# FFN activation conversion: the corner-sum subtractions moved to GpSimd and the per-pair step schedule retimed

A Trainium2 kernel in Tile, reviewed for correctness before it was run.

## The reference

~~~python
import math
import jax, jax.numpy as jnp
from jax import lax
import numpy as np
D_MODEL = 2048
BATCH = 1
SEQ = 256
DEPTH = 2
N_A_LAYERS = DEPTH // 2
N_B_LAYERS = DEPTH - N_A_LAYERS
MEM_LEN = 256
MEM_HEADS = 4
MEM_HEAD_DIM = 128
MEM_WIDTH = MEM_HEADS * MEM_HEAD_DIM
MIX_WIDTH = D_MODEL
POOL_WIDTH = MIX_WIDTH - MEM_WIDTH
POOL_WINDOWS = (2, 4, 8, 16)
N_POOL_GROUPS = len(POOL_WINDOWS)
POOL_GROUP = POOL_WIDTH // N_POOL_GROUPS
DIFF_HEAD_DIM = 64
DIFF_V_DIM = 2 * DIFF_HEAD_DIM
DIFF_HEADS = POOL_WIDTH // DIFF_V_DIM
DIFF_QK_WIDTH = DIFF_HEADS * DIFF_HEAD_DIM
DIFF_V_WIDTH = DIFF_HEADS * DIFF_V_DIM
KV_WIDTH = 2 * DIFF_QK_WIDTH + DIFF_V_WIDTH
ROPE_THETA = 500000.0
ROPE_DIM = DIFF_HEAD_DIM // 4
D_FF = 4 * D_MODEL
Q_BLOCK = 128
EPS = 1e-6
NEG_INF = -1e30
kernel_name = 'yoco_pool_diffattn_memory_hybrid'
def rms_norm(x, g):
    xf = x.astype(jnp.float32)
    y = xf * lax.rsqrt(jnp.mean(xf * xf, axis=-1, keepdims=True) + EPS)
    return (y * g.astype(jnp.float32)).astype(x.dtype)
def rope_tables(seq):
    pos = jnp.arange(seq, dtype=jnp.float32)
    inv = ROPE_THETA ** (-(jnp.arange(ROPE_DIM // 2, dtype=jnp.float32) * 2.0) / ROPE_DIM)
    ang = pos[:, None] * inv[None, :]
    return jnp.cos(ang), jnp.sin(ang)
def partial_rope(t, cos, sin):
    half = ROPE_DIM // 2
    c = cos[None, :, None, :].astype(t.dtype)
    s = sin[None, :, None, :].astype(t.dtype)
    r1, r2, rest = t[..., :half], t[..., half:ROPE_DIM], t[..., ROPE_DIM:]
    return jnp.concatenate([r1 * c - r2 * s, r1 * s + r2 * c, rest], axis=-1)
def causal_multiscale_pool(u):
    B, S, _ = u.shape
    groups = u.astype(jnp.float32).reshape(B, S, N_POOL_GROUPS, POOL_GROUP)
    csum = jnp.cumsum(groups, axis=1)
    t = jnp.arange(S)
    outs = []
    for g, w in enumerate(POOL_WINDOWS):
        cg = csum[:, :, g]
        lag = jnp.pad(cg, ((0, 0), (w, 0), (0, 0)))[:, :S]
        count = jnp.minimum(t + 1, w).astype(jnp.float32)[None, :, None]
        outs.append((cg - lag) / count)
    mean = jnp.stack(outs, axis=2)
    return (mean - groups).astype(u.dtype)
def memory_cross_attention(q, mem, mem_norm_g, w_mem_kv, mq_g, mk_g):
    B, S, _ = q.shape
    M = mem.shape[1]
    mkv = rms_norm(mem, mem_norm_g) @ w_mem_kv
    k = mkv[..., :MEM_WIDTH].reshape(B, M, MEM_HEADS, MEM_HEAD_DIM)
    v = mkv[..., MEM_WIDTH:].reshape(B, M, MEM_HEADS, MEM_HEAD_DIM)
    q = rms_norm(q.reshape(B, S, MEM_HEADS, MEM_HEAD_DIM), mq_g)
    k = rms_norm(k, mk_g)
    s = jnp.einsum('bqhd,bkhd->bhqk', q, k).astype(jnp.float32) * (MEM_HEAD_DIM ** -0.5)
    p = jax.nn.softmax(s, axis=-1).astype(v.dtype)
    o = jnp.einsum('bhqk,bkhd->bqhd', p, v)
    return o.reshape(B, S, MEM_WIDTH)
def differential_attention(q1, q2, k1, k2, v, lam):
    B, S, H, dk = q1.shape
    dv = v.shape[-1]
    nb = S // Q_BLOCK
    scale = dk ** -0.5
    key_pos = jnp.arange(S)
    def blockify(t):
        return t.reshape(B, nb, Q_BLOCK, H, dk).transpose(1, 0, 2, 3, 4)
    def one_block(args):
        q1b, q2b, start = args
        q_pos = start + jnp.arange(Q_BLOCK)
        mask = key_pos[None, :] <= q_pos[:, None]
        def probs(qb, k):
            s = jnp.einsum('bqhd,bkhd->bhqk', qb, k).astype(jnp.float32) * scale
            return jax.nn.softmax(jnp.where(mask, s, NEG_INF), axis=-1)
        a = probs(q1b, k1) - lam * probs(q2b, k2)
        return jnp.einsum('bhqk,bkhd->bqhd', a.astype(v.dtype), v)
    starts = jnp.arange(nb) * Q_BLOCK
    out = lax.map(one_block, (blockify(q1), blockify(q2), starts))
    return out.transpose(1, 0, 2, 3, 4).reshape(B, S, H, dv)
def shared_kv(x, kv_norm, w_kv, k_norm, cos, sin):
    B, S, _ = x.shape
    kv = rms_norm(x, kv_norm) @ w_kv
    k1 = kv[..., :DIFF_QK_WIDTH].reshape(B, S, DIFF_HEADS, DIFF_HEAD_DIM)
    k2 = kv[..., DIFF_QK_WIDTH:2 * DIFF_QK_WIDTH].reshape(B, S, DIFF_HEADS, DIFF_HEAD_DIM)
    v = kv[..., 2 * DIFF_QK_WIDTH:].reshape(B, S, DIFF_HEADS, DIFF_V_DIM)
    k1 = partial_rope(rms_norm(k1, k_norm), cos, sin)
    k2 = partial_rope(rms_norm(k2, k_norm), cos, sin)
    return k1, k2, v
def squared_relu_mlp(h, w1, w2):
    z = jax.nn.relu(h @ w1)
    return (z * z) @ w2
def setup_inputs(seed: int = 0) -> dict:
    key = jax.random.key(seed)
    ks = jax.random.split(key, 20)
    f32 = jnp.float32
    def nrm(k, shape, scale):
        return jax.random.normal(k, shape, f32) * scale
    def gain(k, shape, noise=0.02):
        return 1.0 + noise * jax.random.normal(k, shape, f32)
    return {
        'x': nrm(ks[0], (BATCH, SEQ, D_MODEL), 1.0),
        'mem': nrm(ks[1], (BATCH, MEM_LEN, D_MODEL), 1.0),
        'mix_norm': gain(ks[2], (DEPTH, D_MODEL)),
        'w_in': nrm(ks[3], (DEPTH, D_MODEL, MIX_WIDTH), D_MODEL ** -0.5),
        'w_out': nrm(ks[4], (DEPTH, MIX_WIDTH, D_MODEL), 0.5 * MIX_WIDTH ** -0.5),
        'mem_norm': gain(ks[5], (DEPTH, D_MODEL)),
        'w_mem_kv': nrm(ks[6], (DEPTH, D_MODEL, 2 * MEM_WIDTH), D_MODEL ** -0.5),
        'mem_q_norm': gain(ks[7], (DEPTH, MEM_HEAD_DIM)),
        'mem_k_norm': gain(ks[8], (DEPTH, MEM_HEAD_DIM)),
        'ffn_norm': gain(ks[9], (DEPTH, D_MODEL)),
        'w_ff1': nrm(ks[10], (DEPTH, D_MODEL, D_FF), D_MODEL ** -0.5),
        'w_ff2': nrm(ks[11], (DEPTH, D_FF, D_MODEL), 0.5 * D_FF ** -0.5),
        'pool_w': nrm(ks[12], (N_A_LAYERS, N_POOL_GROUPS, POOL_GROUP, POOL_GROUP), POOL_GROUP ** -0.5),
        'pool_scale': gain(ks[13], (N_A_LAYERS, POOL_WIDTH), 0.1),
        'kv_norm': gain(ks[14], (D_MODEL,)),
        'w_kv': nrm(ks[15], (D_MODEL, KV_WIDTH), D_MODEL ** -0.5),
        'k_norm': gain(ks[16], (DIFF_HEAD_DIM,)),
        'q_norm': gain(ks[17], (N_B_LAYERS, DIFF_HEAD_DIM)),
        'diff_lambda': nrm(ks[18], (N_B_LAYERS, 4, DIFF_HEAD_DIM), 0.1),
        'subln_norm': gain(ks[19], (N_B_LAYERS, DIFF_V_DIM)),
    }
def reference(x, mem, mix_norm, w_in, w_out, mem_norm, w_mem_kv, mem_q_norm, mem_k_norm,
              ffn_norm, w_ff1, w_ff2, pool_w, pool_scale, kv_norm, w_kv, k_norm, q_norm,
              diff_lambda, subln_norm):
    B, S, _ = x.shape
    cos, sin = rope_tables(S)
    sk1 = sk2 = sv = None
    for i in range(DEPTH):
        if i == N_A_LAYERS:
            sk1, sk2, sv = shared_kv(x, kv_norm, w_kv, k_norm, cos, sin)
        u = rms_norm(x, mix_norm[i]) @ w_in[i]
        if i < N_A_LAYERS:
            a = i
            pooled = causal_multiscale_pool(u[..., :POOL_WIDTH])
            token_out = jnp.einsum('bsgc,gcd->bsgd', pooled, pool_w[a]).reshape(B, S, POOL_WIDTH) * pool_scale[a]
            mem_q = u[..., POOL_WIDTH:]
        else:
            b = i - N_A_LAYERS
            lam_init = 0.8 - 0.6 * math.exp(-0.3 * i)
            q1 = u[..., :DIFF_QK_WIDTH].reshape(B, S, DIFF_HEADS, DIFF_HEAD_DIM)
            q2 = u[..., DIFF_QK_WIDTH:2 * DIFF_QK_WIDTH].reshape(B, S, DIFF_HEADS, DIFF_HEAD_DIM)
            q1 = partial_rope(rms_norm(q1, q_norm[b]), cos, sin)
            q2 = partial_rope(rms_norm(q2, q_norm[b]), cos, sin)
            lq = diff_lambda[b].astype(jnp.float32)
            lam = jnp.exp(jnp.sum(lq[0] * lq[1])) - jnp.exp(jnp.sum(lq[2] * lq[3])) + lam_init
            o = differential_attention(q1, q2, sk1, sk2, sv, lam)
            token_out = (rms_norm(o, subln_norm[b]) * (1.0 - lam_init)).reshape(B, S, DIFF_V_WIDTH)
            mem_q = u[..., 2 * DIFF_QK_WIDTH:]
        mem_out = memory_cross_attention(mem_q, mem, mem_norm[i], w_mem_kv[i], mem_q_norm[i], mem_k_norm[i])
        x = x + jnp.concatenate([token_out, mem_out], axis=-1) @ w_out[i]
        x = x + squared_relu_mlp(rms_norm(x, ffn_norm[i]), w_ff1[i], w_ff2[i])
    return x
_drawn_inputs = setup_inputs
def setup_inputs(seed=0):
    import zlib
    import numpy as np
    out = dict(_drawn_inputs(seed))
    spreads = {}
    factors = {'mix_norm': 6.318,
     'mem_norm': 8.0,
     'mem_q_norm': 8.0,
     'mem_k_norm': 8.0,
     'ffn_norm': 3.539,
     'kv_norm': 8.0,
     'k_norm': 8.0,
     'q_norm': 8.0,
     'subln_norm': 8.0}
    for name, (base, spread) in spreads.items():
        noise = np.random.default_rng([zlib.crc32(name.encode()), seed]).standard_normal(out[name].shape)
        drawn = base * np.exp(spread * noise) if base else spread * noise
        out[name] = __import__('jax').numpy.asarray(drawn.astype(out[name].dtype))
    for name, factor in factors.items():
        out[name] = (out[name] * factor).astype(out[name].dtype)
    return out
~~~

## The kernel before

This version passed the check below.

Parts that the change does not touch are left out, as marked.

~~~python
import math
from contextlib import ExitStack
import numpy as np
import concourse.bass as bass
import concourse.tile as tile
from concourse import mybir
from concourse._compat import with_exitstack
F32 = mybir.dt.float32
F32R = mybir.dt.float32r
BF16 = mybir.dt.bfloat16
AF = mybir.ActivationFunctionType
ALU = mybir.AluOpType
AX = mybir.AxisListType
PSUM = bass.MemoryType.PSUM
P = 128
T = 256
NK = 16
HEADS = 12
EPS = 1e-6
LAM_INIT = 0.8 - 0.6 * math.exp(-0.3)
NH = 725
NBLK = 5800
SLOTS, AHEAD, LOADS, KOFF, RAWS = 6, 3, 3, 2, 4
LAG = 4
CN = 0.5 ** (1.0 / 3.0)
LNC = math.log(CN)
G_MIX, G_MEM, G_FFN, G_KV = 0, 32, 64, 96
G_PS, G_MQ, G_MK, G_QN, G_KN, G_SUB = 112, 124, 126, 128, 129, 130
G_QR, G_KR = 131, 163
NPAR = 195
C_ID, C_MASK, C_COS, C_SIN, C_INV = 0, 128, 256, 288, 320
NCST = 336
NLAM = 256
WIN = (2, 4, 8, 16)
# ... lines 35 to 80 left out
class Feed:
    def __init__(self, tc, wst, wpool, rows, plan, dry):
# ... lines 83 to 93 left out
        if not dry:
            self.hi = wpool.tile([P, SLOTS * 512], F32R, name="hi_ring")
            self.lo = wpool.tile([P, SLOTS * 512], F32R, name="lo_ring")
            self.busy = [False] * (SLOTS + 4)
            self.at = 0
    def load(self, upto):
        while self.lp < min(upto, len(self.plan.loads)):
# ... lines 101 to 103 left out
            if r[0] == "N":
                n = min(1024, (self.plan.npos - 8 * r[1]) * P)
                t = self.wpool.tile([P, 1024], F32, tag="raw", bufs=RAWS, name=f"raw{h}")
            else:
                self.turn += 1
                c = self.turn % (3 + len(self.more))
                if c > 2:
                    pool, tag = self.more[c - 3]
                    self.lent[r] = tag
                    t = pool.tile([P, 1024], F32, tag=tag, name=f"slab{h}")
                else:
                    t = self.rows.tile([P, 1024], F32, tag="rows", bufs=3, name=f"slab{h}")
# ... lines 116 to 120 left out
            if r[0] == "S" and r[2] == 0:
                self.nc.gpsimd.dma_start(
                    t[:, 512:1024], self.wst[other, :, 512:1024], accum_op=ALU.add
                )
# ... lines 125 to 140 left out
    def _split(self, job, src, n):
        a = self._slots(n)
        if a is None:
            return False
        if a < SLOTS:
            hi, lo = self.hi[:, a * 512 : (a + n) * 512], self.lo[:, a * 512 : (a + n) * 512]
        else:
            which, c = divmod((a - SLOTS) * 512, 1024)
            hi, lo = (self.extra[which][:, b + c : b + c + n * 512] for b in (0, 1024))
        cast = self.nc.scalar.copy(hi, src)
        if self.pp < 2 or job[0] == "S" and job[2] == 0:
            self.tc.keep_in_program_order(cast)
        self.nc.vector.tensor_sub(lo, src, hi.bitcast(F32))
        self.split[job] = (hi, lo, range(a, a + n))
        return True
    def _prepare(self, p):
        sub, add = self.nc.vector.tensor_sub, self.nc.vector.tensor_add
        self.load(self.plan.need[p] + 1 + LOADS)
        if p[0] == "R":
            if not self._split(p, self.raw[("N", p[1])], 2):
                return False
            del self.raw[("N", p[1])]
            return True
        if p[0] == "N":
            r = ("N", p[1] // 2)
            c = p[1] % 2 * 512
            if not self._split(p, self.raw[r][:, c : c + 512], 1):
                return False
            if c:
                del self.raw[r]
            return True
        ra, rb = self.raw[("S", p[1], 0)], self.raw[("S", p[1], 1)]
        t = ra[:, 0:512]
        if p[0] == "K":
            return True
        src, n = ((ra, 2), (t, 1), (rb, 2), (rb, 2))[p[2]]
        if not self._split(p, src, n):
            return False
        if p[2] == 0:
            sub(t, t, ra[:, 512:1024])
        if p[2] == 2:
            two = rb.rearrange("p (a c) -> p a c", a=2)
            add(two, t.unsqueeze(1).to_broadcast([P, 2, 512]), two)
        if p[2] == 3:
            for r in (("S", p[1], 0), ("S", p[1], 1)):
                del self.raw[r]
                self.lent.pop(r, None)
        return True
    def fill(self, job):
        i = self.plan.where[job]
        while self.pp < min(i + 1 + self.ahead, len(self.plan.prep)):
            if not self._prepare(self.plan.prep[self.pp]):
                assert self.pp > i
                break
            self.pp += 1
    def free(self, job):
        for i in self.split.pop(job)[2]:
            self.busy[i] = False
    def skip(self, what):
        if self.dry:
            self.plan.entries.append(what)
        self.pos += what[4]
    def quad(self, what):
        job = ("N", self.pos // 4)
        if self.dry:
            self.plan.entries.append(what)
            if self.pos % 4 == 0:
                self.plan.jobs.append(job)
                if self.rows_whole:
                    self.plan.whole.add(self.pos // 8)
            return Nothing(), Nothing()
        if self.pos // 8 in self.plan.whole:
            job = ("R", self.pos // 8)
            if self.pos % 8 == 0:
                self.fill(job)
            c = self.pos // 4 % 2 * 512
            return tuple(x[:, c : c + 512] for x in self.split[job][:2])
        if self.pos % 4 == 0:
            self.fill(job)
        return self.split[job][:2]
    def block(self, what):
        hi, lo = self.quad(what)
        s = slice(self.pos % 4 * P, self.pos % 4 * P + P)
        return hi[:, s], lo[:, s]
    def used(self, n=1):
        self.pos += n
        if self.dry:
            self.plan.npos = self.pos
        elif (self.pos - 1) // 8 in self.plan.whole:
            if self.pos % 8 == 0:
                self.free(("R", self.pos // 8 - 1))
        elif self.pos % 4 == 0:
            self.free(("N", self.pos // 4 - 1))
    def slab(self, rows):
        if self.dry:
            self.plan.slabs.append(rows)
        self.slab_no += 1
        return self.slab_no - 1
    def job(self, n, j):
        job = ("S", n, j)
        if self.dry:
            self.plan.jobs.append(job)
            return Nothing(), Nothing()
        self.fill(job)
        return self.split[job][:2]
    def job_used(self, n, j):
        if not self.dry:
            self.free(("S", n, j))
STEPS = (1, 2, 3, 4, 6, 7, 8, 10)
NB = 26
PHASES = (
    ("A", 0, 2), ("B", 0, 6), ("A", 2, 11), ("B", 6, 16), ("A", 11, 21), ("B", 16, 26), ("A", 21, 32)
)
GENTLE = (1, 2, 5, 6)
LAST = len(PHASES) - 1
def ffn_plan(tiles):
    ready = {}
    for t, what in enumerate(tiles):
        if what[0] == "f" and what[1] % 2:
            ready[what[1] // 2] = t + LAG
    jobs = [(p, i, j) for p, (_, a, b) in enumerate(PHASES) for i in range(a, b) for j in range(4)]
    items = []
    turns = {}
    phase = since = 0
    for t, what in enumerate(tiles):
        room = 2 if phase == 0 or phase in GENTLE and since < 2 else 4
        since += 1
        first = len(items)
        while jobs and room and ready[jobs[0][1]] <= t and jobs[0][0] == phase:
            items.append(("s", *jobs.pop(0)))
            room -= 1
            if not jobs or jobs[0][0] != phase:
                items.append(("end", phase))
                if PHASES[phase][2] == NB:
                    turns = {61 + h: h for h in range(4)}
                phase += 1
                since = 0
                break
        if t in turns:
            assert len(items) - first > 2
            items.insert(first + 1, ("turn", turns[t]))
        items.append(what)
    assert not jobs
    return items
class Halves:
    def __init__(self, parts, n=NK // 2):
        self.parts = parts
        self.n = n
    def __getitem__(self, key):
        p, k, *rest = key
        n = self.n
        if isinstance(k, slice):
            h = k.start // n
            k = slice(k.start - n * h, k.stop - n * h)
        else:
            h, k = divmod(k, n)
        return self.parts[h][(p, k, *rest)]
@with_exitstack
def trunk(ctx: ExitStack, tc: tile.TileContext, *args):
    plan = Plan()
    none = Nothing()
    program(none, none, plan, True, *[none] * len(args))
    plan.close()
    program(ctx, tc, plan, False, *args)
    return plan.order
def program(ctx, tc, plan, dry, xT, memT, par, lam, cst, wst, yT):
    nc = tc.nc
    cp = ctx.enter_context(tc.tile_pool(name="cp", bufs=1))
    sp = ctx.enter_context(tc.tile_pool(name="sp", bufs=1))
    wp = ctx.enter_context(tc.tile_pool(name="wp", bufs=1))
    tp = ctx.enter_context(tc.tile_pool(name="tp", bufs=1))
    vp = ctx.enter_context(tc.tile_pool(name="vp", bufs=1))
    pp = ctx.enter_context(tc.tile_pool(name="pp", bufs=1, space=PSUM))
    dp = ctx.enter_context(tc.tile_pool(name="dp", bufs=1, space=bass.MemoryType.DRAM))
    nc.scalar.preload_act_table_set("natural_log_exp_and_others")
    feed = Feed(tc, wst, wp, tp, plan, dry)
    acc = {}
    pend = {}
    now = [0]
    def at(d, fn, rank=0):
        pend.setdefault(now[0] + d, []).append((rank, fn))
    def tick():
        now[0] += 1
        for _, fn in sorted(pend.pop(now[0], []), key=lambda r: r[0]):
            fn()
    def flush():
        while pend:
            tick()
    def vt(name):
        return vp.tile([P, T], F32, tag="v", bufs=6, name=name)
    def bk(tag, name, shape=(P, 512)):
        return pp.tile(list(shape), F32, tag=tag, bufs=1, name=name)
    turnm = [0]
    def mmt(name):
        turnm[0] += 1
        return bk(f"m{(turnm[0] - 1) % 3}", name)
    def stt(out, a, s, b, op0, op1, **kw):
        nc.vector.scalar_tensor_tensor(out=out, in0=a, scalar=s, in1=b, op0=op0, op1=op1, **kw)
    param = cp.tile([P, NPAR], F32, name="param")
    const = cp.tile([P, NCST - P], F32, name="const")
    def in_halves(name):
        return Halves(
            [sp.tile([P, NK // 2, 512], F32R, tag=f"S2{i}", name=f"{name}{i}") for i in "ab"]
        )
    memraw = sp.tile([P, NK, T], F32, tag="S1", name="memraw")
    def resid_part(i, name):
        if i == "a":
            both = sp.tile([P, 8, T], F32, tag="resida", name=name)
            return [both[:, 0:4, :], both[:, 4:8, :]]
        return [sp.tile([P, 4, T], F32, tag=f"resid{i}", name=name)]
    resid = Halves([x for i in "acd" for x in resid_part(i, f"resid{i}")], 4)
    gmem = cp.tile([P, NK], F32, name="gmem")
    nc.scalar.dma_start(gmem, par[:, G_MEM : G_MEM + NK])
# ... lines 354 to 372 left out
    ones_d = cp.tile([P, P], F32, name="ones_d")
    ones_h = cp.tile([P, 2], F32, name="ones_h")
    eps = cp.tile([P, 1], F32, name="eps")
    lnc = cp.tile([P, 1], F32, name="lnc")
    nc.vector.memset(ones_d, 1.0 / 2048)
    ones_r = cp.tile([P, P], F32R, name="ones_r")
    nc.vector.tensor_copy(ones_r, ones_d)
    nc.vector.memset(eps, EPS)
    nc.vector.memset(lnc, LNC)
    nc.gpsimd.memset(ones_h, 1.0 / 128)
    warm = pp.tile([P, P], F32, tag="st", bufs=1, name="warm")
    for _ in range(9):
# ... lines 385 to 397 left out
    def rough(lns, n):
        w = [cp.tile([P, 16], F32, tag="w8", bufs=8, name="rc")[:, :n] for _ in range(2)]
# ... lines 400 to 403 left out
    def rsqrt_cols(out, v, h=None):
        n = v.shape[-1]
        if h is None:
            h = rough([(slice(0, n), v, {})], n)
        w = [cp.tile([P, 16], F32, tag="w8", bufs=8, name="rc")[:, :n] for _ in range(2)]
# ... lines 409 to 411 left out
    def stat(name):
        return pp.tile([P, T], F32, tag="st", bufs=1, name=name)
# ... lines 414 to 446 left out
    def wide_step(ps, what, xs, k, i=None, w_first=False):
        i = k if i is None else i
        hi, lo = feed.quad(what)
        xh, xl = ([xs[:, k, o + t * P : o + t * P + P] for t in range(2)] for o in (0, T))
# ... lines 451 to 477 left out
    def rstd_from(name):
        st = stat("st_" + name)
        parts = tp.tile([P, 2, T], F32R, tag="rowsq", bufs=1, name="parts")
# ... lines 481 to 483 left out
        r = vp.tile([P, T], F32, tag="r_" + name, name="r_" + name)
        rsqrt(r, st)
        return r
    def columns(name):
# ... lines 488 to 493 left out
        v = cp.tile([P, 2], F32, tag="m2", bufs=12, name="cv")
        nc.vector.tensor_scalar_add(v, st[:, 0:4].rearrange("p (a b) -> p a b", b=2)[:, :, 0], EPS)
        col = cp.tile([P, 2], F32, tag="c_" + name, name="c_" + name)
        rsqrt_cols(col, v)
        col2 = cp.tile([P, 2], F32, tag="d_" + name, name="d_" + name)
        nc.vector.tensor_mul(col2, col, col)
        return col, col2
    def key_rows(ps, cols, d):
        n = 512 // d
        raw = tp.tile([P, 2, 512], F32, tag="rows", bufs=3, name="krow")
        v = vp.tile([P, 2, n], F32, tag="w16", bufs=6, name="kv")
        for t in range(2):
            nc.scalar.activation(raw[:, t, :], ps[t], AF.Copy, scale=cols[0][:, t : t + 1])
            sq = tp.tile([P, 512], F32, tag="rowsq", bufs=1, name="ksq")
# ... lines 508 to 513 left out
        y = vp.tile([P, 2 * n], F32, tag="w16", bufs=6, name="ky")
        rsqrt_cols(y, v)
        for t in range(2):
            rows = raw[:, t, :].rearrange("p (h d) -> p h d", d=d)
            yb = y[:, t * n : t * n + n].unsqueeze(2).to_broadcast([P, n, d])
            nc.vector.tensor_mul(rows, rows, yb)
        return raw
    def query_rows(ps, cols, d):
        raw = tp.tile([P, 2, 512], F32, tag="rows", bufs=3, name="qrow")
        n = 512 // d
        v = vp.tile([P, 2 * n], F32, tag="w16", bufs=6, name="qv")
        for t in range(2):
            nc.scalar.copy(raw[:, t, :], ps[t])
            sq = tp.tile([P, 512], F32, tag="rowsq", bufs=1, name="qsq")
# ... lines 528 to 537 left out
    def query_scale(v, cols):
        n = v.shape[-1] // 2
        y = vp.tile([P, 2 * n], F32, tag="y16", bufs=3, name="qy")
# ... lines 541 to 546 left out
    def rope(raw, tabs):
        rows = raw.rearrange("p t (h d) -> p t h d", d=64)
        c, s = (x.rearrange("p (t d) -> p t d", t=2).unsqueeze(2) for x in tabs)
        a = cp.tile([P, 2, 8, 16], F32, tag="rope_a", bufs=1, name="ra")
        b = vp.tile([P, 2, 8, 16], F32, tag="rope_b", bufs=1, name="rb")
        nc.vector.tensor_mul(a, rows[:, :, :, 0:16], c.to_broadcast([P, 2, 8, 16]))
        nc.vector.tensor_mul(
            b[:, :, :, 0:8], rows[:, :, :, 8:16], s[:, :, :, 0:8].to_broadcast([P, 2, 8, 8])
        )
        nc.vector.tensor_mul(
            b[:, :, :, 8:16], rows[:, :, :, 0:8], s[:, :, :, 8:16].to_broadcast([P, 2, 8, 8])
        )
        nc.vector.tensor_add(rows[:, :, :, 0:16], a, b)
    def rope_tables(g, name):
        tabs = []
        for i, c in enumerate((C_COS, C_SIN)):
            t = cp.tile([P, 32], F32, name=f"{name}{i}")
            gb = param[:, g + 16 * i : g + 16 * i + 16].unsqueeze(1).to_broadcast([P, 2, 16])
            nc.vector.tensor_mul(
                t.rearrange("p (a b) -> p a b", a=2),
# ... lines 567 to 587 left out
    def mem_query(src, gq, cols):
        q = [vp.tile([P, T], F32R, tag="v", bufs=6, name=f"mq{i}") for i in range(2)]
# ... lines 590 to 593 left out
        y = cp.tile([P, 2], F32, tag="m2", bufs=12, name="mq_y")
# ... lines 595 to 603 left out
        def root(st):
            v2 = cp.tile([P, 2], F32, tag="m2", bufs=12, name="mq_v")
# ... lines 606 to 614 left out
    def mem_head(q, y, k, v, e, pT, out, lag, tag, o_tag):
        def scores():
# ... lines 617 to 623 left out
            m = cp.tile([P, 2], F32, tag="m2", bufs=12, name="mm_max")
            nc.vector.tensor_reduce(out=m, in_=s, axis=AX.X, op=ALU.max, negate=True)
            nc.vector.tensor_mul(m, m, y)
            z = cp.tile([P, 2], F32, tag="m2", bufs=12, name="mm_sum")
# ... lines 628 to 632 left out
            def norm():
                zr = cp.tile([P, 2], F32, tag="m2", bufs=12, name="mm_rec")
# ... lines 635 to 656 left out
                    nc.tensor.matmul(
                        o, v(mb)[a], pT[:, b, mb, :],
                        start=mb + a + b == 0, stop=mb == 1 and a == 1,
                    )
            nc.scalar.copy(out[:, 0:T], o)
            nc.vector.tensor_sub(out[:, T : 2 * T], o, out[:, 0:T].bitcast(F32))
        at(lag, scores, 3)
        at(lag + 4, turn, 2)
        at(lag + 8, pv, 1)
    def mem_gain(l):
        g = cp.tile([P, 1], F32, tag=f"mqg{l}", name=f"mqg{l}")
        nc.vector.tensor_scalar_mul(g, gcol(G_MQ + l), 128.0 ** -0.5)
        return g
    def add_square(key, src, first, act=False):
        if first:
            acc[key] = vp.tile([P, T], F32, tag="acc", bufs=1, name="acc")
            nc.gpsimd.tensor_mul(acc[key], src, src)
            return
        sq = vt("psq")
        if act:
            nc.scalar.activation(sq, src, AF.Square)
        else:
            nc.gpsimd.tensor_mul(sq, src, src)
        nc.gpsimd.tensor_add(acc[key], acc[key], sq)
    def later_square(n):
        if n == 0:
            acc["x"] = vp.tile([P, T], F32, tag="acc", bufs=1, name="acc")
            nc.scalar.activation(acc["x"], resid[:, 0, :], AF.Square)
            return
        sq = vt("later")
        nc.scalar.activation(sq, resid[:, n, :], AF.Square)
        nc.vector.tensor_add(acc["x"], acc["x"], sq)
    def resid_add(ps, n):
        nc.vector.tensor_add(resid[:, n, :], resid[:, n, :], ps[:, 0:T])
        nc.vector.tensor_add(resid[:, n, :], resid[:, n, :], ps[:, T : 2 * T])
    def resid_done(n, splits, square=True):
        for dst, g in splits:
            split_gain(dst[:, n, :], resid[:, n, :], gcol(g + n))
        if square:
            add_square("x", resid[:, n, :], n == 0)
    def ffn(l, xs, tag, done):
        if l:
            za = in_halves("za1")
        else:
            za = sp.tile([P, NK, 512], F32R, tag="S1", name="za0")
        zb = sp.tile([P, NK, 512], F32R, tag=tag, name=f"zb{l}")
        room = sp.tile([P, 4096], F32, tag="big", name=f"room{l}")
        feed.rows_whole = True
        pairs = [room[:, 1024 * j : 1024 * j + 1024] for j in range(3)]
        douts = [room[:, 3072 + 512 * j : 3584 + 512 * j] for j in range(2)]
        r2, r2c = [], []
        banks = []
        downs = [0]
        spots = [x[:, 2 * j : 2 * j + 2, :] for x in (za, zb) for j in range(8)]
        kept = dp.tile([P, NK, T], F32, tag="kept", name=f"kept{l}")
        for j in (2, 3, 0, 1):
            nc.sync.dma_start(kept[:, 4 * j : 4 * j + 4, :], resid.parts[j])
        def reload(tags):
            for i in tags:
                assert f"resid{i}" not in feed.lent.values()
                for j, x in enumerate(resid_part(i, f"resid{i}{l}"), "abcd".index(i)):
                    resid.parts[j] = x
                    nc.sync.dma_start(x, kept[:, 4 * j : 4 * j + 4, :])
        feed.more = [] if dry else [(sp, f"resid{i}") for i in "cd"]
        spare = list(range(len(spots)))
        zat, sat, due = {}, {}, {}
        feed.extra = [] if dry else [
            sp.tile([P, 2048], F32R, tag=tag, name=f"slot{l}") for tag in ("half", "resida")
        ]
        def take():
            return spare.pop(0)
        def left(i, what):
            due[i].remove(what)
            if what in "AB" and not {"A", "B"} & set(due[i]):
                spare.append(sat.pop(i))
            if not due[i]:
                spare.append(zat.pop(i))
        def zs(i):
            return spots[zat[i]]
        def z(j):
            return zs(j // 2)[:, j % 2, :]
        def sit(i):
            return spots[sat[i]].rearrange("p a c -> p (a c)")
        def both(i):
            return pairs[i % 3].rearrange("p (a c) -> p a c", a=2)
        def convert(i, late):
            y = both(i)
            u, v = y[:, :, 0:T], y[:, :, T : 2 * T]
            part = pairs[i % 3].rearrange("p (a c) -> p a c", c=P)
            a11, a21, s3, s4, a12, a22, _, s2 = (part[:, c, :] for c in range(8))
            sums = pairs[i % 3].rearrange("p (a c) -> p a c", a=2)[:, :, T : 2 * T]
            def add():
                nc.vector.tensor_add(u, u, v)
            def relu():
                nc.scalar.activation(u, u, AF.Relu)
            def square():
                nc.scalar.activation(u, u, AF.Square)
            def high():
                zat[i] = take()
                due[i] = ["A"] + (["B"] if i < NB else ["N"] * 8)
                nc.scalar.copy(zs(i)[:, :, 0:T], u)
            def low():
                zz = zs(i)
                nc.vector.tensor_sub(zz[:, :, T : 2 * T], u, zz[:, :, 0:T].bitcast(F32))
            def combine():
                nc.vector.tensor_sub(s3, a21, a11)
                nc.vector.tensor_sub(
                    part[:, 6:8, :], a22.unsqueeze(1).to_broadcast([P, 2, P]), part[:, 1:3, :]
                )
                nc.vector.tensor_sub(s4, a12, s2)
            def sums_high():
                sat[i] = take()
                nc.scalar.copy(sit(i)[:, 0:512].rearrange("p (a c) -> p a c", a=2), sums)
            def sums_low():
                h, l = (sit(i)[:, c : c + 512].rearrange("p (a c) -> p a c", a=2) for c in (0, 512))
                nc.vector.tensor_sub(l, sums, h.bitcast(F32))
            steps = (add, relu, square, high, low, combine, sums_high, sums_low)
            for d, fn in zip(late, steps):
                at(d, fn)
        def narrow(ps, w, n, ks, src):
            for j in range(0, len(ks), 2):
                two = []
                for k in ks[j : j + 2]:
                    two.append((k, *feed.block((w, l, k, n, 1))))
                    feed.used()
                for k, hi, lo in two:
                    nc.tensor.matmul(ps, hi, src(k), start=k == ks[0], stop=False)
                for k, hi, lo in two:
                    nc.tensor.matmul(
                        ps[:, T : 2 * T], lo, src(k)[:, 0:T], start=False, stop=k == ks[-1]
                    )
                if j % 4 == 2:
                    tick()
        def up_tile(j, ps):
            narrow(ps, "w_ff1", j, list(range(NK)), lambda k: xs[:, k, :])
            if j == 1:
                feed.ahead = 5
                r2c.append(columns("x")[1])
                r2.append(rstd_from("x"))
                nc.scalar.activation(r2[0], r2[0], AF.Square)
            nc.scalar.copy(pairs[j // 2 % 3][:, 512 * (j % 2) : 512 * (j % 2) + 512], ps)
            if j % 2:
                convert(j // 2, (1, 1, 2, 2, 3, 4, 5, 6) if j == 63 else STEPS)
        def add_down(n, dout):
            d = dout[:, 0:T]
            nc.vector.tensor_add(d, d, dout[:, T : 2 * T])
            nc.vector.tensor_mul(d, d, r2[0])
            nc.vector.tensor_add(resid[:, n, :], resid[:, n, :], d)
        def add_two(n):
            d = room[:, 3072:4096].rearrange("p (a t) -> p a t", a=2)
            u = d[:, :, 0:T]
            nc.vector.tensor_add(u, u, d[:, :, T : 2 * T])
            nc.vector.tensor_mul(u, u, r2[0].unsqueeze(1).to_broadcast([P, 2, T]))
            nc.vector.tensor_add(resid[:, n : n + 2, :], resid[:, n : n + 2, :], u)
            done(n)
            done(n + 1)
        def down_tile(q, n, ps):
            ks = list(range(2 * NB, 4 * NK))
            if l == 1 and q == 3 and n == 7:
                narrow(ps, "w_ff2", n, ks[:-4], z)
                end = mmt("end")
                nc.scalar.copy(douts[downs[0] % 2], ps)
                add_down(n, douts[downs[0] % 2])
                for k in ks[-4:]:
                    hi, lo = feed.block(("w_ff2", l, k, n, 1))
                    zk = z(k)
                    nc.tensor.matmul(end[:, 0:T], hi, zk[:, 0:T], start=k == ks[-4], stop=False)
                    nc.tensor.matmul(end[:, 0:T], hi, zk[:, T : 2 * T], start=False, stop=False)
                    nc.tensor.matmul(end[:, 0:T], lo, zk[:, 0:T], start=False, stop=k == ks[-1])
                    feed.used()
                tick()
                for i in range(NB, 32):
                    left(i, "N")
                rest = douts[(downs[0] + 1) % 2][:, 0:T]
                nc.vector.tensor_mul(rest, end[:, 0:T], r2[0])
                nc.vector.tensor_add(resid[:, n, :], resid[:, n, :], rest)
                done(n)
                return
            narrow(ps, "w_ff2", n, ks, z)
            for i in range(NB, 32):
                left(i, "N")
            if n < 6:
                nc.scalar.copy(douts[n % 2], ps)
                if n % 2:
                    at(1, lambda: add_two(n - 1))
                return
            dout = douts[downs[0] % 2]
            downs[0] += 1
            nc.scalar.copy(dout, ps)
            def add():
                add_down(n, dout)
                if q == 3:
                    done(n)
            at(1, add)
        def bank():
            return pp.tile([P, 512], F32, tag="st", bufs=1, name="x_bank")
        def slab_jobs(p, i):
            half, begin, end = PHASES[p]
            n = feed.slab(
                [
                    [("w_ff2", l, 2 * i + k, c + 2 * (half == "A"), 4) for c in range(2)]
                    for k in range(2)
                ]
            )
            def plain(c, t):
                zk = zs(i)[:, c, :]
                return zk[:, t * P : t * P + P], zk[:, T + t * P : T + t * P + P]
            def summed(c):
                return sit(i)[:, c * P : c * P + P], sit(i)[:, 512 + c * P : 512 + c * P + P]
            sides = (
                ((0, lambda: plain(0, 0)), (1, lambda: summed(0))),
                ((2, lambda: summed(3)),),
                ((3, lambda: plain(1, 0)), (4, lambda: summed(1))),
                ((5, lambda: plain(1, 1)), (6, lambda: summed(2))),
# ... lines 871 to 885 left out
        def open_banks():
            ms = [f"m{(turnm[0] + i) % 3}" for i in range(3)]
            for p, tag in enumerate((*ms, "n0", "n1", "o", "t")):
                banks.append(bk(tag, f"p{p}"))
        part, turns, fetched, staged = {}, [], [], []
        def finish_banks(p):
            half, begin, end = PHASES[p]
            p1, p7, p6, p2, p3, p4, p5 = banks
            banks.clear()
            if p == LAST:
                upp, low = (
                    tp.tile([P, 2, 512], F32, tag="rows", bufs=3, name=f"c_{x}") for x in "ab"
                )
                x0, x2 = upp[:, 0, :], upp[:, 1, :]
            else:
                low = room[:, 3072:4096].rearrange("p (a c) -> p a c", a=2)
                x0 = tp.tile([P, 512], F32, tag="acc2", bufs=1, name="c_x")
                x2 = tp.tile([P, 512], F32, tag="rowsq", bufs=1, name="c_y")
            x3, x1 = low[:, 0, :], low[:, 1, :]
            corners = ((x0, x2), (x3, x1))
            add, sub = nc.vector.tensor_add, nc.vector.tensor_sub
            nc.scalar.copy(x0, p1)
            nc.scalar.copy(x1, p5)
            sub(x2, x0, p6)
            add(x3, x2, p7)
            add(x0, x0, p2)
# ... lines 912 to 916 left out
            sides = ((x0, 0), (x2, 1), (low, slice(2, 4)))
            old = part.get(half) if p < LAST else None
            def scale():
                for side, t in ((x0, 0), (x2, 0), (low, 1)):
# ... lines 921 to 925 left out
            def gather():
                for side, c in sides:
                    nc.gpsimd.dma_start(side, old[:, c, :], accum_op=ALU.add)
            def park():
                for side, c in sides:
                    if old is None:
                        nc.sync.dma_start(part[half][:, c, :], side)
                    else:
                        nc.gpsimd.dma_start(part[half][:, c, :], side, accum_op=ALU.add)
            def turn(h):
                c = 2 * h + 8 * (half == "A")
# ... lines 937 to 966 left out
            if not whole:
                if old is None:
                    part[half] = dp.tile([P, 4, 512], F32, tag=f"part{half}", name=f"part{l}{p}")
# ... lines 970 to 983 left out
        def go(some):
            for at_, what in some:
                if what[0] == "s":
# ... lines 987 to 999 left out
                    if (p, i, j) == (LAST, 27, 3):
                        for t in range(2):
                            fetched.append(spots[take()])
                            nc.sync.dma_start(
                                fetched[t].bitcast(F32), part["A"][:, 2 * t : 2 * t + 2, :]
                            )
                    if (p, i, j) == (LAST, 28, 3):
# ... lines 1007 to 1036 left out
    big = sp.tile([P, 4096], F32, tag="big", name="big0")
    half = sp.tile([P, 2048], F32R, tag="half", name="half0")
# ... lines 1039 to 1046 left out
    mems = sp.tile([P, NK, 512], F32R, tag="S0", name="mems0")
# ... lines 1048 to 1052 left out
    def two_squares(key, src, k):
        two = src[:, k : k + 2, :].rearrange("p a t -> p (a t)")
        if k == 0:
            acc[key] = tp.tile([P, 2 * T], F32, tag="acc2", bufs=1, name="acc2")
            nc.scalar.activation(acc[key], two, AF.Square)
            return
        sq = tp.tile([P, 512], F32, tag="rowsq", bufs=1, name="sq2")
        nc.scalar.activation(sq, two, AF.Square)
        nc.vector.tensor_add(acc[key], acc[key], sq)
        if k == NK - 2:
            both, acc[key] = acc[key], vp.tile([P, T], F32, tag="acc", bufs=1, name="acc")
# ... lines 1064 to 1088 left out
    pooled = sp.tile([P, NK, 512], F32R, tag="S1", name="pooled")
# ... lines 1090 to 1094 left out
    mv = [tp.tile([P, 2, 512], F32R, tag="rows", bufs=3, name="mv0"), pooled[:, 12:14, :]]
# ... lines 1096 to 1099 left out
    cat = sp.tile([P, NK, 512], F32R, tag="S0", name="cat0")
# ... lines 1101 to 1103 left out
    ld = cp.tile([P, 2], F32, tag="m2", bufs=12, name="ld")
# ... lines 1105 to 1108 left out
    le = cp.tile([P, 2], F32, tag="m2", bufs=12, name="le")
    nc.scalar.activation(le, ld, AF.Exp)
    nlam = cp.tile([P, 1], F32, name="nlam")
# ... lines 1112 to 1127 left out
    mq0 = [
        tp.tile([P, 4, T], F32R, tag="rows", bufs=3, name="mq0"),
# ... lines 1130 to 1143 left out
    def group_u(g):
# ... lines 1145 to 1164 left out
        def mean():
            stt(res, cur[:, :, 16:], 1.0 / w, up[:, :, 16:], ALU.mult, ALU.subtract)
            inv = const[:, C_INV - P : C_INV - P + w].unsqueeze(1).to_broadcast([P, 3, w])
            nc.vector.tensor_mul(res[:, :, 0:w], cur[:, :, 16 : 16 + w], inv)
            nc.vector.tensor_sub(res[:, :, 0:w], res[:, :, 0:w], up[:, :, 16 : 16 + w])
# ... lines 1170 to 1185 left out
    def out_tiles(l, cat, lead, ks, fx, between):
        first = [mmt("wo") for _ in range(3)]
        for i, part in enumerate(lead):
            for n in range(3):
                a_part(first[n], "w_out", l, n, part, cat, first=i == 0, last=False)
        between()
        for n in range(NK):
# ... lines 1193 to 1216 left out
    def mem_again(p):
        mraw[p] = wp.tile([P, 4, T], F32, tag="raw", bufs=RAWS, name="memraw1")
        nc.sync.dma_start(mraw[p], memT[:, 4 * p : 4 * p + 4, :])
    def mem_ring(k):
        if k == 0:
            mraw["ring"] = sp.tile([P, 4, 512], F32R, tag="half", name="mring")
# ... lines 1223 to 1232 left out
    x_mx = sp.tile([P, NK, 512], F32R, tag="S0", name="x_mx")
# ... lines 1234 to 1237 left out
    kv = sp.tile([P, 4096], F32, tag="big", name="big1")
# ... lines 1239 to 1256 left out
    mv1 = tp.tile([P, 2, 512], F32, tag="rows", bufs=3, name="mv1")
    for t in range(2):
        nc.scalar.activation(mv1[:, t, :], vps[t], AF.Copy, scale=mem_c[0][:, t : t + 1])
    cat1 = sp.tile([P, NK, 512], F32R, tag="S1", name="cat1")
# ... lines 1261 to 1272 left out
    qcol = cp.tile([P, 1], F32, name="qcol")
# ... lines 1274 to 1295 left out
    att = sp.tile([P, 4096], F32, tag="S2a", name="att")
# ... lines 1297 to 1304 left out
    mkv = sp.tile([P, 2, 2, 1024], F32R, tag="S2b", name="mkv")
    pT1 = []
    def split_mem(i, src):
# ... lines 1308 to 1311 left out
        if i:
            pT1.append(tp.tile([P, 2, 2, T], F32R, tag="rows", bufs=3, name="pT1"))
# ... lines 1314 to 1318 left out
    qodd = sp.tile([P, 4, 512], F32R, tag="half", name="qodd")
# ... lines 1320 to 1327 left out
    def turn_queries(rows, i, block, spot):
# ... lines 1329 to 1345 left out
        both = wp.tile([P, 2, 512], F32R, tag="raw", bufs=RAWS, name="both")
# ... lines 1347 to 1353 left out
    gsub = cp.tile([P, 1], F32, name="gsub")
    nc.vector.tensor_scalar_mul(gsub, gcol(G_SUB), 1.0 - LAM_INIT)
    idb = cp.tile([P, P], BF16, name="idb")
    nc.vector.tensor_copy(idb, ident)
    mkb = cp.tile([P, P], BF16, name="mkb")
# ... lines 1359 to 1361 left out
    def diff_head(h, q, y, lag):
# ... lines 1363 to 1365 left out
        ez = vp.tile([P, 2], F32, tag="m4", bufs=6, name="ez")
        def scores():
            s1 = bk("n0", "s1", (P, 2, T))
            s0 = bk("n1", "s0", (P, 2, P))
            for s, n in ((s1, T), (s0, P)):
                for i in range(2):
# ... lines 1372 to 1376 left out
                    if i == 0:
                        nc.tensor.matmul(
                            s[:, :, n - P : n], idb, mkb.unsqueeze(1).to_broadcast([P, 2, P]),
                            start=False, stop=False,
                        )
            mx = vp.tile([P, 4], F32, tag="m4", bufs=6, name="mx")
            z = vp.tile([P, 4], F32, tag="m4", bufs=6, name="z")
# ... lines 1384 to 1394 left out
            def norm():
                z0, z1 = (z.rearrange("p (t m) -> p t m", m=2)[:, :, m] for m in range(2))
                zr = cp.tile([P, 2], F32, tag="m2", bufs=12, name="zr")
                nc.vector.reciprocal(zr, z1)
                zl = cp.tile([P, 2], F32, tag="m2", bufs=12, name="zl")
# ... lines 1400 to 1414 left out
        def pv():
# ... lines 1416 to 1420 left out
            ss = cp.tile([P, 2], F32, tag="m2", bufs=12, name="o_ss")
# ... lines 1422 to 1430 left out
            def norm():
                v = cp.tile([P, 2], F32, tag="m2", bufs=12, name="o_v")
                stt(v, ss, 1.0 / P, ez, ALU.mult, ALU.add)
                yo = cp.tile([P, 2], F32, tag="m2", bufs=12, name="o_y")
# ... lines 1435 to 1476 left out
    fx1 = sp.tile([P, NK, 512], F32R, tag="S0", name="fx1")
# ... lines 1478 to 1483 left out
    left = {n: NK for n in range(5)}
    for n, part in parts + [(n, range(NK)) for n in range(5, NK)]:
        first = n not in opened
        if first:
            opened[n] = bk(spots[n % 5], "wo")
        left[n] = left.get(n, NK) - len(part)
        a_part(opened[n], "w_out", 1, n, part, cat1, first=first, last=left[n] == 0)
        if left[n] == 0:
            resid_add(opened[n], n)
# ... lines 1493 to 1532 left out
def kernel(**inputs):
# ... lines 1534 to 1546 left out
    args = [
        nc.dram_tensor(n, v.shape, mybir.dt.from_np(v.dtype), kind="ExternalInput").ap()
        for n, v in arrays.items()
    ]
    args.append(nc.dram_tensor("in_w", (NH, P, 1024), F32, kind="ExternalInput").ap())
    args.append(nc.dram_tensor("out_y", (P, NK, T), F32, kind="ExternalOutput").ap())
# ... lines 1553 to 1572 left out
~~~

## The change

Each pair of up-projection tiles is squared, split into high and low parts, and combined into the sums that the seven-product block scheme consumes. The change moves the three `combine` subtractions from VectorE to GpSimd for every pair but the last, which keeps its short schedule on VectorE. `combine` now starts at tick 4, right after `square`, and the split of the sums waits until ticks 12 and 13 so that the slower engine has time to finish. The aim is to relieve VectorE, which also carries the weight splits, without stalling ScalarE or VectorE on GpSimd.

~~~diff
--- before.py
+++ after.py
@@ -245,9 +245,9 @@
         return self.split[job][:2]
     def job_used(self, n, j):
         if not self.dry:
             self.free(("S", n, j))
-STEPS = (1, 2, 3, 4, 6, 7, 8, 10)
+STEPS = (1, 2, 3, 4, 7, 4, 12, 13)
 NB = 26
 PHASES = (
     ("A", 0, 2), ("B", 0, 6), ("A", 2, 11), ("B", 6, 16), ("A", 11, 21), ("B", 16, 26), ("A", 21, 32)
 )
@@ -757,14 +757,13 @@
                 nc.scalar.copy(zs(i)[:, :, 0:T], u)
             def low():
                 zz = zs(i)
                 nc.vector.tensor_sub(zz[:, :, T : 2 * T], u, zz[:, :, 0:T].bitcast(F32))
+            sub = nc.gpsimd.tensor_sub if late is STEPS else nc.vector.tensor_sub
             def combine():
-                nc.vector.tensor_sub(s3, a21, a11)
-                nc.vector.tensor_sub(
-                    part[:, 6:8, :], a22.unsqueeze(1).to_broadcast([P, 2, P]), part[:, 1:3, :]
-                )
-                nc.vector.tensor_sub(s4, a12, s2)
+                sub(s3, a21, a11)
+                sub(part[:, 6:8, :], a22.unsqueeze(1).to_broadcast([P, 2, P]), part[:, 1:3, :])
+                sub(s4, a12, s2)
             def sums_high():
                 sat[i] = take()
                 nc.scalar.copy(sit(i)[:, 0:512].rearrange("p (a c) -> p a c", a=2), sums)
             def sums_low():
~~~

## The check

The check is the build for the chip, then a run in the instruction-level simulator with its race detector on. The run must end, and the outputs must be finite and agree with the reference within bounds. The ways it can end:

A. it passes
B. a data race: two accesses to the same memory (SBUF, PSUM or DRAM) that nothing orders, a PSUM bank conflict among them
C. a semaphore race: a wait that different increments can meet, or an increment or clear that is not ordered with a wait and can change what the wait sees
D. deadlock or hang: instructions wait on each other for ever, whether the build finds the cycle, the simulator stops, or the run times out
E. NaN or inf turns up in an output or on the way
F. wrong values: finite, but they differ from the reference by more than the check allows
G. a read of memory that was never written or still holds another tile's data, or an access out of bounds
H. the build refuses the kernel: no space, an operand or instruction that the hardware rules do not allow, or a check of the builder such as low-precision accumulation
I. the chip stops the program with an error

## The review, before the run

**Step order inside `convert`.** `steps` is (add, relu, square, high, low, combine, sums_high, sums_low). The new ticks are add 1, relu 2, square 3, high 4, low 7, combine 4, sums_high 12, sums_low 13. `combine` reads the `u` quarters (a11, a21, a12, a22) and writes only the `v` quarters (parts 2, 3, 6, 7). `v` was consumed by `add` at tick 1. `low` at tick 7 still finds `u` intact. Safe.

**GpSimd operands.** All operands are fp32 in SBUF, with no PSUM. `part[:, 6:8, :]` does not overlap `part[:, 1:3, :]`. The chain s3, then s1/s2, then s4 is ordered by Tile's semaphores. The subtraction is plain fp32, so numerics hold. `late is STEPS` is true for every pair but the last, because the same global tuple is passed. Safe.

**Reuse of `pairs[i % 3]`.** `narrow` over 16 ks ticks at j = 2, 6, 10, 14, so each up tile gives 4 ticks. Pair i+3 first writes the buffer after five more tiles, which is at least 20 ticks. The last access is at 13. Safe.

**Spots.** `sums_high` takes its spot later than before, so no more spots are held at any moment. `spare.pop(0)` cannot run dry where it did not before. Safe.

**GpSimd queue.** The accumulating DMAs share the queue with `combine`. `combine` waits only on earlier ScalarE and VectorE work, and no new tile or slot is introduced. Deadlock is unlikely.

**Pairs at the end.** Pair 30 converts after tile 61. Its `low` at 7 falls within the 8 ticks of tiles 62 and 63, before the down tiles. Pair 31 keeps its short schedule. Safe.

**Production of the sums against their first use.** This place deserves the least trust. Tracing order alone decides whether a matmul sees the write. If the read is traced first, Tile makes the write wait for the read, not the reverse.

`ffn_plan` sets `ready[what[1] // 2] = t + LAG` with `LAG = 4` and inserts slab jobs before tile t. Pair 0 is complete after tile 1, so `ready[0] = 5`. Phase 0 is `("A", 0, 2)` with room 2, so jobs (0, 0, 0) and (0, 0, 1) are placed directly before tile 5.

Between `convert(0)` and that point only tiles 2, 3 and 4 run, with no slab job among them. That is 3 × 4 = 12 ticks. `sums_high` at 12 has just run, so `sat[0]` exists and tracing raises no KeyError. `sums_low` at 13 has not run.

Job 0's sides are `plain(0, 0)` and `summed(0)`. The latter returns `sit(i)[:, c * P : ...]` and `sit(i)[:, 512 + c * P : ...]`. The second slice is the low half that `sums_low` writes.

With the old schedule the last step was 10, two ticks inside the limit. With 13 the low half is one tick late, unless the omitted slab code ticks before or between its sides. Every visible `tick()` outside `flush` follows its matmuls, so a tick at the end of the job is more likely.

Later pairs may have slab ticks in between. Assuming one tick per job, pair 1 gets 12 plus 4 before its first job; the first pair of each layer is exposed without that assumption.

**What the miss looks like.** In layer 0 `sit(0)` is a spot of `za0` under tag "S1", which `pooled` and `memraw` held earlier. The low half has not been written in `za0` at that point. The simulator would refuse the read as another tile's bytes. Without that refusal, the first pair's product would use stale low parts.

**Chances**
- A: 0.34
- B: 0.02
- C: 0.01
- D: 0.04
- E: 0.02
- F: 0.06
- G: 0.48
- H: 0.03
- I: 0.00

Forecast: G.

## The result

The version read memory that it had not written, or went out of bounds.

~~~text
RuntimeError: Attempt to read data for sbuf tensor za0_2623 (id: 225) accessed memory that's potentially conflicting with
  - pooled_537 (line 1088, id: 62)
~~~

## The repair

A later version passed the same check. Against the failing version:

~~~diff
--- before.py
+++ after.py
@@ -240,19 +240,19 @@
         job = ("S", n, j)
         if self.dry:
             self.plan.jobs.append(job)
             return Nothing(), Nothing()
         self.fill(job)
         return self.split[job][:2]
     def job_used(self, n, j):
         if not self.dry:
             self.free(("S", n, j))
-STEPS = (1, 2, 3, 4, 7, 4, 12, 13)
+STEPS = (1, 2, 3, 4, 6, 4, 9, 10)
 NB = 26
 PHASES = (
     ("A", 0, 2), ("B", 0, 6), ("A", 2, 11), ("B", 6, 16), ("A", 11, 21), ("B", 16, 26), ("A", 21, 32)
 )
 GENTLE = (1, 2, 5, 6)
 LAST = len(PHASES) - 1
 def ffn_plan(tiles):
     ready = {}
     for t, what in enumerate(tiles):
~~~

## Why

**The fault.** `STEPS = (1, 2, 3, 4, 7, 4, 12, 13)` puts `sums_low` at 13 ticks after `convert`. The first consumer of pair 0 is traced after only 12.

**The count.** `narrow` runs `for j in range(0, len(ks), 2)` and ticks when `j % 4 == 2`. An up tile passes 16 values of k, so it ticks at j = 2, 6, 10 and 14, which is 4 ticks. `convert(0, ...)` is called at the end of up tile 1.

`ffn_plan` sets `ready[what[1] // 2] = t + LAG` with `LAG = 4`, so `ready[0]` is 5. Its loop emits slab jobs before `items.append(what)`. The first job of pair 0 therefore stands after tiles 2, 3 and 4 and before tile 5. No slab job can come earlier, because `jobs[0]` belongs to pair 0. Three tiles give 12 ticks. This takes the up tiles to be the first entries of the list in order, which the omitted code would show.

**What is written by then.** The high step of pair 0 took spot 0 at tick 4. At tick 12 `sums_high` runs `sat[i] = take()` and gets spot 1, because callbacks of one tick and equal rank keep their insertion order and pair 1's `high`, also due then, was queued later. Spots 0 to 7 lie in `za`, so spot 1 is in `za0`. Only columns 0 to 511 of `sit(0)` are written, by the copy to `sit(i)[:, 0:512]`.

The low half is the tensor_sub into `l`, columns 512 to 1023, and it is due at tick 13. The first job's sides are `plain(0, 0)` and `summed(0)`. The latter returns `sit(i)[:, 512 + c * P : 512 + c * P + P]`, which lies in that half.

**How the message arises.** `za0` and `pooled` share tag "S1". The bytes of the low half were not yet written through `za0`, so they still count as `pooled`'s. The read was traced before the write, so the dependency tracking can only make the write wait for the read. It cannot supply the missing write. The message names exactly these two tensors. Had `sums_high` been missing as well, `sat[i]` would have failed as a dictionary lookup while the program was being built.

**The repair.** The only changed line is `STEPS = (1, 2, 3, 4, 6, 4, 9, 10)`.
- `sums_low` going from 13 to 10 removes the fault. It is now traced two ticks before the first job, and the matmul depends on it. This is a cure, not a silenced check.
- `sums_high` going from 12 to 9 is not needed by the count against the job, since it already ran on the last tick before it. It is needed once `sums_low` stands at 10, because `sums_low` looks up `sat[i]` and reads the high half, so `sums_high` must run first. It also restores margin.
- `low` going from 7 to 6 has nothing to do with the fault. Tick 7 is well before 12.

The move of the `combine` subtractions to `nc.gpsimd.tensor_sub` and the start of `combine` at tick 4 both remain in the passing version. Neither caused the failure.

**Not settled.** The message does not name the pair, the half or the reading instruction. The three numbers changed together and were not run one at a time. The omitted lines of the slab job could hold ticks, but the count agrees with the failure only if none comes before the first read of `summed(0)`. Whether layer 1 would have failed in the same way is not run; its count is the same as far as the printed code shows.

## On a chip

It would do harm on a chip: the matmul would read whatever earlier data lay in the low half of the first pair's sums, and the proper write would land only after the read, so the product would be wrong with no error raised. This rests on the code's order and was not run on a chip.

## The review in hindsight

The review named the cause and the right letter. The deciding step was to turn `LAG = 4` into ticks: "That is 3 × 4 = 12 ticks", set against 12 for `sums_high` and 13 for `sums_low`. It then separated the two steps. The spot exists, so no lookup fails, but the half at `512 + c * P` is unwritten. It also foresaw that the tile refused would be in `za0` under the tag of `pooled`, as the tool message shows.

It cleared the GpSimd move on its own merits, and the repair keeps that move. It marked possible ticks in the omitted slab code as the open point, which was the correct condition on the forecast. One claim remains untested by the run: that layer 1 shares the fault.

## What to carry to other kernels

When steps are deferred by a tick count, convert the consumer's earliest position into the same ticks and compare it with the last producing step, for the first item as well as the steady state. The first item may have the fewest ticks in between, because no consumer job has yet run that could add any. Automatic dependency tracking follows the order in which code is traced, so a write traced after its read is made to wait for that read instead of feeding it. When a change both moves work to another engine and retimes it, check the two separately: here the engine move passed under the repaired times, and the fault lay in one of the new times.
